# A change to a kernel

A Trainium2 kernel in Tile. Each change is traced through the code before it is run; then its result is given, and at the end why.

## The inputs

From the reference program:

~~~python
D_MODEL = 1024
BATCH = 1
SEQ = 512
DEPTH = 4
CHUNK = 64
N_MIXERS = 3
EPS = 1e-6
POOL_WINDOWS = (2, 4, 8, 16)
N_POOL_GROUPS = len(POOL_WINDOWS)
POOL_GROUP = D_MODEL // N_POOL_GROUPS
SB_HEAD_DIM = 64
SB_HEADS = D_MODEL // SB_HEAD_DIM
Q_BLOCK = 128
S5_GROUP = 16
S5_GROUPS = D_MODEL // S5_GROUP
S5_STATE = 64
S5_DT_MIN = 1e-3
S5_DT_MAX = 1e-1
MEM_LEN = 256
XA_HEADS = 4
XA_HEAD_DIM = D_MODEL // XA_HEADS
D_FF = ((8 * D_MODEL // 3 + 127) // 128) * 128
CONV_WIDTH = 3
N_POOL_LAYERS = (DEPTH + 2) // 3
N_SB_LAYERS = (DEPTH + 1) // 3
N_S5_LAYERS = DEPTH // 3
DEPTH_2 = 2
D_MIX = D_MODEL
N_GROUPS = 4
GROUP_WIDTH = D_MIX // N_GROUPS
HEAD_DIM = 64
GROUP_HEADS = GROUP_WIDTH // HEAD_DIM
MLA_Q_LORA = D_MODEL // 4
MLA_KV_LORA = D_MODEL // 8
MLA_NOPE = HEAD_DIM
MLA_ROPE = HEAD_DIM // 2
MLA_V = HEAD_DIM
ROPE_BASE = 10000.0
DIFF_QK = HEAD_DIM // 2
IDX_HEADS = 8
IDX_DIM = 32
TOPK_MAX = 256
NUM_BUCKETS = 32
MAX_DISTANCE = 128
NORM_EPS = 1e-6
NEG = -1e30
def setup_inputs(seed=0):
    out = dict(first_inputs(seed))
    for name, value in second_inputs(seed + 1).items():
        if name != "x":
            out[name + "_2"] = value
    return out
def setup_inputs(seed=0):
    import zlib
    import numpy as np
    out = dict(_drawn_inputs(seed))
    spreads = {}
    factors = {'s5_a_re': 8.0,
     's5_a_im': 2.996,
     's5_log_dt': 3.078,
     's5_b_re': 3.983,
     's5_b_im': 4.035,
     's5_c_re': 4.004,
     's5_c_im': 4.049,
     'xa_norm_g': 8.0,
     'mem_norm_g': 7.109,
     'ffn_conv_b': 3.369,
     'mla_qa_g_2': 8.0,
     'mla_kva_g_2': 8.0,
     'diff_lambda_2': 4.036,
     'diff_subln_g_2': 3.488}
    for name, (base, spread) in spreads.items():
        noise = np.random.default_rng([zlib.crc32(name.encode()), seed]).standard_normal(out[name].shape)
        drawn = base * np.exp(spread * noise) if base else spread * noise
        out[name] = __import__('jax').numpy.asarray(drawn.astype(out[name].dtype))
    for name, factor in factors.items():
        out[name] = (out[name] * factor).astype(out[name].dtype)
    return out
~~~

## The kernel

This version passes the check below. Parts that the changes do not touch are left out, as marked.

~~~python
import math
from contextlib import ExitStack
import concourse.bass as bass
import concourse.tile as tile
from concourse import mybir
F32 = mybir.dt.float32
F32R = mybir.dt.float32r
BF16 = mybir.dt.bfloat16
I32 = mybir.dt.int32
AF = mybir.ActivationFunctionType
ALU = mybir.AluOpType
PSUM = bass.MemoryType.PSUM
DRAM = bass.MemoryType.DRAM
D, S, MEM, DEPTH, DFF = 1024, 512, 256, 4, 2816
EPS = 1e-6
NEG = -1e30
KB = D // 128
NB = S // 128
FB = DFF // 128
WINDOWS = (2, 4, 8, 16)
VEC = {}
def _vec(name, n):
    VEC[name] = (sum(c for _, c in VEC.values()), n)
for _l in range(DEPTH):
    for _n in ("mixg", "xag", "memg", "ffng"):
        _vec(f"{_n}{_l}", 8)
    for _k in range(3):
        _vec(f"cw{_l}_{_k}", 2 * FB)
    _vec(f"cb{_l}", 2 * FB)
for _j in range(2):
    _vec(f"poolsc{_j}", 8)
# ... lines 32 to 35 left out
    for _k in range(3):
        _vec(f"cv{_j}_{_k}", 2)
_vec("fin", 8)
_vec("fing", 8)
NVEC = sum(c for _, c in VEC.values())
# ... lines 41 to 54 left out
class Ker:
    def __init__(self, ctx, tc, I, out, dbg=None, upto=99):
        self.ctx, self.tc, self.nc, self.I, self.out, self.dbg, self.upto = ctx, tc, tc.nc, I, out, dbg, upto
        nc = self.nc
        P = lambda name, **k: ctx.enter_context(tc.tile_pool(name=name, bufs=1, **k))
        self.cp = P("const")
        self.wp = P("w")
        self.ap_ = P("act")
        self.tp = P("tmp")
        self.psp = P("ps", space=PSUM)
        self.dp = P("dram", space=DRAM)
        self.vec = self.cp.tile([128, NVEC], F32, name="vec")
# ... lines 67 to 75 stand in the diff
        nc.vector.memset(self.ones[:, 2:3], 1.0 / 128)
        nc.vector.memset(self.ones[:, 3:4], 1.0)
    def v(self, name, i):
        o, n = VEC[name]
        assert i < n
        return self.vec[:, o + i:o + i + 1]
    def T(self, shape=(128, 512), dt=F32, bufs=8, tag="t", name="t"):
        return self.tp.tile(list(shape), dt, tag=tag, name=name, bufs=bufs)
    def A(self, shape=(128, 2, 512), dt=F32R, name="a"):
        return self.ap_.tile(list(shape), dt, tag="a", name=name, bufs=18)
    def acc(self, shape=(128, 512), name="acc"):
        return self.psp.tile(list(shape), F32, tag="acc", name=name, bufs=3)
    def pops(self, shape=(128, 512), name="po"):
        return self.psp.tile(list(shape), F32, tag="po", name=name, bufs=1)
    def zps(self, shape=(128, 512), name="z"):
        return self.psp.tile(list(shape), F32, tag="z", name=name, bufs=2)
    def trps(self, shape=(128, 512), name="tr"):
        return self.psp.tile(list(shape), F32, tag="tr", name=name, bufs=2)
    def split(self, hi, lo, src, g=None):
        nc = self.nc
        if g is None:
            nc.scalar.activation(hi, src, AF.Copy)
            nc.vector.tensor_sub(lo, src, hi.bitcast(F32))
        else:
            nc.scalar.activation(hi, src, AF.Copy, scale=g)
            nc.vector.scalar_tensor_tensor(lo, src, g, hi.bitcast(F32), op0=ALU.mult, op1=ALU.subtract)
    def wload(self, ap, n):
        raw = self.wp.tile([128, 1024], F32, tag="wr", name="wr", bufs=2)
        hi = self.wp.tile([128, 1024], F32R, tag="wh", name="wh", bufs=3)
        lo = self.wp.tile([128, 1024], F32R, tag="wl", name="wl", bufs=3)
        self.nc.sync.dma_start(raw[:, :n], ap)
        self.split(hi[:, :n], lo[:, :n], raw[:, :n])
        return hi, lo
    def mm3(self, ps, w, x, first, last):
        t = self.nc.tensor
        t.matmul(ps, w[0], x[0], start=first, stop=False)
        t.matmul(ps, w[0], x[1], start=False, stop=False)
        t.matmul(ps, w[1], x[0], start=False, stop=last)
    def lin(self, ps, wname, m, xs, k0=0):
        W = self.I[wname]
        n = len(xs)
        for p in range(0, n, 8):
            c = min(8, n - p)
            hi, lo = self.wload(W[m][:, (k0 + p) * 128:(k0 + p + c) * 128], c * 128)
            for i in range(c):
                s = slice(i * 128, (i + 1) * 128)
                x = xs[p + i]
                self.mm3(ps, (hi[:, s], lo[:, s]), (x[:, 0, :], x[:, 1, :]), p + i == 0, p + i == n - 1)
    def sumsq(self, blocks):
# ... lines 125 to 127 left out
        for i, b in enumerate(blocks):
# ... lines 129 to 132 left out
            else:
                sq.append(t)
        return sq
    def rsq(self, sq, col, n=S, ncol=1):
        nc = self.nc
        nb = n // 128
        ps = self.trps([128, nb], name="rps")
# ... lines 140 to 148 left out
    def bcast(self, rt, n=S, tag="rb"):
        nc = self.nc
        ps = self.trps([128, n], name="rbps")
        for b in range(n // 128):
            nc.tensor.transpose(ps[:, b * 128:(b + 1) * 128], rt[:, b:b + 1].to_broadcast([128, 128]), self.ident)
        rb = self.T((128, n), tag=tag, name=tag, bufs=2 if tag == "rb" else 1)
        nc.scalar.activation(rb, ps, AF.Copy)
        return rb
    def norm(self, blocks, colname=0):
        sq = self.sumsq(blocks)
        rt = self.rsq(sq, self.ones[:, colname:colname + 1])
        return rt, self.bcast(rt)
    def splits(self, blocks, gname):
        out = []
        for k, b in enumerate(blocks):
            x = self.A(name="xs")
            self.split(x[:, 0, :], x[:, 1, :], b, self.v(gname, k))
            out.append(x)
        return out
    bg = None
    def tick(self, n=1):
        for _ in range(n):
            if self.bg is not None and next(self.bg, 0) == 0:
                self.bg = None
    def dump(self, name, blocks=None):
# ... lines 174 to 218 stand in the diff
            pss = [self.acc([128, 2, 256], name="vps") for _ in range((nb + 1) // 2)]
            for kp in range(2):
                hi, lo = self.wload(self.I[wname][i0 + 2 * q + kp], 1024)
                for k in range(4):
                    kk = kp * 4 + k
                    c = slice(k * 256, (k + 1) * 256)
                    for b in range(nb):
                        t = slice(b * 128, (b + 1) * 128)
                        self.mm3(pss[b // 2][:, b % 2, :], (xs[kk][:, 0, t], xs[kk][:, 1, t]), (hi[:, c], lo[:, c]),
# ... lines 228 to 238 stand in the diff
            if 0 < k < KB - 1:
                nc.gpsimd.tensor_add(sq[0], sq[0], t)
            else:
                sq.append(t)
        rt = self.rsq(sq, self.ones[:, 0:1], n=MEM)
        self.rtm = self.cp.tile([128, 2], F32, name="rtm")
        nc.vector.tensor_copy(self.rtm, rt[:, :2])
        self.rbm = self.bcast(rt, n=MEM, tag="rbm")
    def mem_kv(self, l, kvp):
        nc = self.nc
        K = lambda name, shape: self.T(shape, tag="kvt", name=name, bufs=2)
        ms = []
        for k in range(KB):
            mt = K("mt", (128, MEM))
            nc.sync.dma_start(mt, self.I["mem"][:, k, :])
            if k % 2 == 0:
                x = self.A((128, 2, 2, MEM), name="mx")
            self.split(x[:, k % 2, 0, :], x[:, k % 2, 1, :], mt, self.v(f"memg{l}", k))
            ms.append(x[:, k % 2])
        kt = kvp.tile([128, KB, 2, MEM], F32R, tag="kt", name="kt")
        vt = kvp.tile([128, 2, 2, D], F32R, tag="vt", name="vt")
        def work():
            for mp in range(KB // 2):
                ps = self.acc([128, 2, MEM], name="kps")
                for i in range(2):
                    hi, lo = self.wload(self.I["xa_wk"][l * 8 + 2 * mp + i], 1024)
                    for k in range(KB):
# ... lines 266 to 280 stand in the diff
        _, rb = self.norm(self.h)
        os_ = []
        with self.tc.tile_pool(name=f"xa{l}", bufs=1) as mp:
            def queries(hd):
                qs = []
                for i in range(2):
                    ps = self.acc(name="qps")
                    self.lin(ps, "xa_wq", l * 8 + hd * 2 + i, xs)
                    t = self.T(name="qf")
                    nc.vector.tensor_mul(t, ps, rb)
                    q = self.A(name="q")
                    self.split(q[:, 0, :], q[:, 1, :], t)
                    qs.append(q)
                return qs
            def attend(hd, qs):
                probs = []
                for bp in range(2):
                    z = self.zps([128, 2, MEM], name="xz")
                    for i in range(2):
                        b = 2 * bp + i
                        t = slice(b * 128, (b + 1) * 128)
                        for d in range(2):
                            kk = hd * 2 + d
                            self.mm3(z[:, i, :], (qs[d][:, 0, t], qs[d][:, 1, t]), (kt[:, kk, 0, :], kt[:, kk, 1, :]),
# ... lines 305 to 308 left out
                    p = mp.tile([128, 2, MEM], F32, tag="p", name="p", bufs=4)
# ... lines 310 to 315 left out
                    probs.append(p)
                pts = []
                for mb in range(2):
# ... lines 319 to 322 left out
                    pt = mp.tile([128, 2, S], F32R, tag="pt", name="pt", bufs=2)
                    self.split(pt[:, 0, :], pt[:, 1, :], tr)
                    pts.append(pt)
                for d in range(2):
                    ps = self.pops(name="ops")
                    c = hd * 256 + d * 128
                    for mb in range(2):
                        self.mm3(ps, (vt[:, mb, 0, c:c + 128], vt[:, mb, 1, c:c + 128]),
                                 (pts[mb][:, 0, :], pts[mb][:, 1, :]), mb == 0, mb == 1)
                    o = self.A(name="o")
                    self.split(o[:, 0, :], o[:, 1, :], ps)
                    os_.append(o)
            q = [queries(0), queries(1)]
            attend(0, q[0])
            q.append(queries(2))
            attend(1, q[1])
            q.append(queries(3))
# ... lines 340 to 342 left out
    def project(self, xs, wname, m0, k0=0):
        for m in range(KB):
            ps = self.acc(name="wps")
            self.lin(ps, wname, m0 + m, xs, k0)
            self.nc.vector.tensor_add(self.h[m], ps, self.h[m])
    def ffn(self, l):
        nc = self.nc
        xs = self.splits(self.h, f"ffng{l}")
        _, rb = self.norm(self.h)
        def up(i):
            cs = []
            for part in range(2):
                m = part * FB + i
                ps = self.acc(name="ups")
                self.lin(ps, "ffn_w_up", l * 2 * FB + m, xs)
                u = self.T((128, 2 + S), name="u")
                nc.gpsimd.memset(u[:, 0:2], 0.0)
                nc.vector.tensor_mul(u[:, 2:], ps, rb)
                c = self.T(name="c")
                nc.scalar.activation(c, u[:, 2:], AF.Identity, scale=self.v(f"cw{l}_2", m), bias=self.v(f"cb{l}", m))
                nc.vector.scalar_tensor_tensor(c, u[:, 1:1 + S], self.v(f"cw{l}_1", m), c, op0=ALU.mult, op1=ALU.add)
                nc.vector.scalar_tensor_tensor(c, u[:, 0:S], self.v(f"cw{l}_0", m), c, op0=ALU.mult, op1=ALU.add)
                cs.append(c)
# ... lines 366 to 368 left out
            x = self.A(name="hid")
            self.split(x[:, 0, :], x[:, 1, :], p)
# ... lines 371 to 373 left out
            self.project(hid, "ffn_w_down", l * 8, k0)
        a = [up(i) for i in range(0, 8)]
        b = [up(i) for i in range(8, 12)]
        down(a, 0)
        b += [up(i) for i in range(12, 16)]
        c = [up(i) for i in range(16, 19)]
# ... lines 380 to 386 stand in the diff
        with self.tc.tile_pool(name="sb", bufs=1) as mp:
            one = self.ones[:, 3:4]
# ... lines 389 to 395 stand in the diff
                for part in range(2):
                    ps = self.acc(name="qkps")
                    self.lin(ps, "sb_wqk", part * 8 + pr, xs)
                    t = mp.tile([128, S], F32, tag="qk", name="qk", bufs=4)
                    nc.vector.tensor_mul(t, ps, rb)
                    qk.append(t)
                return qk
            def attend(pr, qk):
                q, k = qk
                po = self.pops()
                for hd in range(2):
                    rows = slice(hd * 64, hd * 64 + 64)
                    head = pr * 2 + hd
                    for qb in range(NB):
                        n = 128 * (qb + 1)
                        z = self.zps([128, n], name="sz")
                        nc.tensor.matmul(z, q[rows, qb * 128:n], k[rows, :n], start=True, stop=False)
                        nc.tensor.matmul(z[:, n - 128:], self.identb, self.sbmask, start=False, stop=True)
# ... lines 414 to 417 left out
                        pc = mp.tile([128, S + 1], F32, tag="pc", name="pc", bufs=2)
                        nc.gpsimd.memset(pc[:, n:n + 1], 1.0)
                        nc.vector.tensor_tensor_scan(pc[:, :n][:, ::-1], om[:, ::-1], one.to_broadcast([128, n]), 1.0,
                                                     op0=ALU.mult, op1=ALU.mult)
                        nc.gpsimd.tensor_mul(beta, beta, pc[:, 1:n + 1])
                        tr = self.trps([128, n], name="atp")
                        for kb in range(qb + 1):
                            c = slice(kb * 128, (kb + 1) * 128)
                            nc.tensor.transpose(tr[:, c], beta[:, c], self.ident)
                        at = self.T((128, n), name="at")
                        nc.vector.tensor_copy(at, tr)
                        for kb in range(qb + 1):
                            c = slice(kb * 128, (kb + 1) * 128)
                            nc.tensor.matmul(po[rows, qb * 128:n], vts[kb][:, head * 64:head * 64 + 64], at[:, c],
                                             start=kb == 0, stop=kb == qb)
                o = self.A(name="o")
                self.split(o[:, 0, :], o[:, 1, :], po)
                os_.append(o)
# ... lines 436 to 443 stand in the diff
        V = nc.vector
        self.msc = self.dp.tile([8, 128, 1024], F32, name="msc")
        self.osc = self.dp.tile([8, 128, 8, 128], F32, name="osc")
        self.tfin = self.dp.tile([8, 128, 1024], F32, name="tfin")
        self.tsc = self.dp.tile([64, 16, 240], F32, name="tsc")
        fsc = self.dp.tile([512, 128], F32, name="fsc")
# ... lines 450 to 452 left out
        with self.tc.tile_pool(name="s5p", bufs=1) as mp:
            X = {}
            for n in ("a_re", "a_im", "dt"):
                X[n] = mp.tile([128, 32], F32, name="s5" + n)
                nc.sync.dma_start(X[n], self.I["s5_" + n])
            M = 12582912.0
            def expm1(src, n):
# ... lines 460 to 463 left out
                V.tensor_scalar(k, x, 1.0 / math.log(2.0), M, op0=ALU.mult, op1=ALU.add)
                V.tensor_scalar_add(k, k, -M)
                V.scalar_tensor_tensor(x, k, -0.693359375, x, op0=ALU.mult, op1=ALU.add)
                V.scalar_tensor_tensor(x, k, 2.12194440e-4, x, op0=ALU.mult, op1=ALU.add)
                c = [1.0 / math.factorial(i) for i in range(9)]
                V.tensor_scalar(p, x, c[8], c[7], op0=ALU.mult, op1=ALU.add)
                V.tensor_mul(p, p, x)
                for i in range(6, 0, -1):
                    V.scalar_tensor_tensor(p, p, c[i], x, op0=ALU.add, op1=ALU.mult)
                sI = mp.tile([128, n], I32, tag="e4", name="s")
                V.tensor_scalar(sI, k, 127.0, 8388608.0, op0=ALU.add, op1=ALU.mult)
# ... lines 475 to 478 left out
                V.scalar_tensor_tensor(p, sf, -1.0, p, op0=ALU.add, op1=ALU.add)
                return p, e
            _, dt = expm1(X["dt"], 32)
# ... lines 482 to 485 left out
            mult = [1, 2, 3, 4, 5, 6, 7, 8, 16, 32, 64, 128, 256]
            NM = len(mult)
            ang = mp.tile([128, NM, 32], F32, name="ang")
            mag = mp.tile([128, 8, 32], F32, name="mag")
            for i, m in enumerate(mult):
# ... lines 491 to 493 left out
            yield
# ... lines 495 to 497 left out
            yield
# ... lines 499 to 503 left out
            V.tensor_scalar(sn, af, 1.0 / (2 * math.pi), M, op0=ALU.mult, op1=ALU.add)
# ... lines 505 to 508 left out
            for c in (c1, c2, c3):
                V.scalar_tensor_tensor(af, sn, -c, af, op0=ALU.mult, op1=ALU.add)
# ... lines 511 to 514 left out
            V.tensor_scalar(sn, y2, sc[6], sc[5], op0=ALU.mult, op1=ALU.add)
            V.tensor_mul(sn, sn, y2)
            for i in range(4, 0, -1):
                V.scalar_tensor_tensor(sn, sn, sc[i], y2, op0=ALU.add, op1=ALU.mult)
            V.scalar_tensor_tensor(sn, sn, 1.0, af, op0=ALU.add, op1=ALU.mult)
            yield
            cc = [(-1) ** i / f(2 * i) for i in range(8)]
            V.tensor_scalar(cm, y2, cc[7], cc[6], op0=ALU.mult, op1=ALU.add)
            V.tensor_mul(cm, cm, y2)
            for i in range(5, 0, -1):
                V.scalar_tensor_tensor(cm, cm, cc[i], y2, op0=ALU.add, op1=ALU.mult)
            V.scalar_tensor_tensor(cm, cm, 1.0, sn, op0=ALU.add, op1=ALU.mult)
# ... lines 527 to 533 left out
            pr = mp.tile([128, 9, 32], F32, name="pr")
            pi = mp.tile([128, 9, 32], F32, name="pi")
            V.memset(pr[:, 0, :], 1.0)
            V.memset(pi[:, 0, :], 0.0)
            V.tensor_mul(pr[:, 1:9, :], ex, cos3[:, 0:8, :])
# ... lines 539 to 607 left out
            for pc in range(4):
# ... lines 609 to 661 left out
                for f in range(4):
# ... lines 663 to 669 left out
                    nc.scalar.activation(tp.rearrange("p g (i j) -> p g i j", i=16),
                                         t8.rearrange("p g (j i) -> p g i j", i=16), AF.Copy)
                    nc.sync.dma_start(self.tfin[pc * 2 + f // 2][:, (f % 2) * 512:(f % 2 + 1) * 512],
                                      tp.rearrange("p g x -> p (g x)"))
                    yield
    def s5_tables(self, mp):
        V = self.nc.vector
        self.tbs = []
        for pc in range(4):
            gs = slice(pc * 8, pc * 8 + 8)
# ... lines 680 to 695 left out
            self.tbs.append(tb)
            yield
    def s5_setup(self):
        yield from self.s5_params()
        self.s5ctx = ExitStack()
        mp = self.s5ctx.enter_context(self.tc.tile_pool(name="s5", bufs=1))
        yield from self.s5_tables(mp)
    def s5_mixer(self, l, kvwork):
        nc = self.nc
        V = nc.vector
        usc = self.dp.tile([D, 8, 64], F32, name="usc")
        ysc = self.dp.tile([D, 8, 64], F32, name="ysc")
        with self.s5ctx:
            _, rb = self.norm(self.h)
            for k in range(KB):
                u = self.T((128, 8, 64), name="u5")
                V.scalar_tensor_tensor(u[:, ::-1, :].rearrange("p j c -> p c j"),
                                       self.h[k].rearrange("p (c j) -> p c j", j=8),
                                       self.v(f"mixg{l}", k), rb.rearrange("p (c j) -> p c j", j=8),
                                       op0=ALU.mult, op1=ALU.mult)
                nc.sync.dma_start(usc[k * 128:(k + 1) * 128], u)
            for pc in range(4):
                ms = []
                for hf in range(2):
                    m = self.A((128, 4, 2, 128), F32, name="wm")
                    nc.sync.dma_start(m, self.msc[pc * 2 + hf].rearrange("p (g r q) -> p g r q", g=4, r=2))
                    ms.append(m)
                U = self.A((128, 16, 64), F32, name="U")
                nc.sync.dma_start(U, usc[pc * 256:(pc + 1) * 256].rearrange("(g i) j c -> (i j) g c", i=16))
                gs = slice(pc * 8, pc * 8 + 8)
# ... lines 726 to 729 left out
                vp = [self.zps([128, 8, 64], name="vp") for _ in range(2)]
                for hf in range(2):
                    m = ms[hf]
                    for gl in range(4):
                        for g2 in range(2):
                            rows = slice(64 * g2, 64 * g2 + 64)
                            for r in range(2):
                                nc.tensor.matmul(vp[r][rows, hf * 4 + gl, :], m[:, gl, r, rows],
                                                 U[:, hf * 8 + gl * 2 + g2, :], start=True, stop=True)
                Sx = self.A((128, 2, 8, 64), F32, name="Sx")
# ... lines 740 to 747 left out
                Wx = self.A((128, 2, 512), F32, name="Wx")
                for r in range(2):
                    V.tensor_tensor_scan(Wx[:, r, :], rh.rearrange("p g c -> p (g c)"),
                                         Sx[:, r].rearrange("p g c -> p (g c)"), 0.0, op0=ALU.mult, op1=ALU.add)
                W4 = Wx.rearrange("p r (g c) -> p r g c", c=64)
                X = self.A((128, 2, 8, 64), F32, name="X")
                nc.gpsimd.memset(X[:, :, :, 0:1], 0.0)
                up, dn = slice(0, 64), slice(64, 128)
# ... lines 756 to 767 left out
                yp = [self.trps([128, 8, 64], name="yp") for _ in range(2)]
                for hf in range(2):
                    o = self.A((128, 8, 128), F32, name="wo")
                    nc.sync.dma_start(o, self.osc[pc * 2 + hf])
                    T8 = self.A((128, 8, 128), F32, name="T8")
                    nc.sync.dma_start(T8, self.tfin[pc * 2 + hf].rearrange("p (g q) -> p g q", g=8))
                    for g in range(8):
                        y = yp[g % 2][:, hf * 4 + g // 2, :]
                        nc.tensor.matmul(y, T8[:, g, :], U[:, hf * 8 + g, :], start=True, stop=False)
                        nc.tensor.matmul(y, o[:, g, :], X[:, g % 2, hf * 4 + g // 2, :], start=False, stop=True)
                for g2 in range(2):
                    ys = self.T((128, 8, 64), name="ys")
# ... lines 780 to 786 stand in the diff
                nc.sync.dma_start(y, ysc[k * 128:(k + 1) * 128])
                x = self.A(name="yx")
                pm = lambda a: a.rearrange("p (c j) -> p c j", j=8)
                src = y.rearrange("p j c -> p c j")
                nc.scalar.activation(pm(x[:, 0, :]), src, AF.Copy)
                V.tensor_sub(pm(x[:, 1, :]), src, pm(x[:, 0, :]).bitcast(F32))
                xs.append(x)
            for m in range(KB):
                pg = self.acc(name="pg")
                self.lin(pg, "s5_w_glu", KB + m, xs)
                sg = self.T(name="sg")
                nc.scalar.activation(sg, pg, AF.Sigmoid)
                pv = self.acc(name="pv")
                self.lin(pv, "s5_w_glu", m, xs)
                V.tensor_mul(sg, sg, pv)
                nc.gpsimd.tensor_add(self.h[m], self.h[m], sg)
    def bias_tiles(self, bp):
# ... lines 804 to 806 left out
        nc.sync.dma_start(tb, self.I["rel_bias"])
        rs = self.T((12, 512), name="rs0")
        rs1 = self.T((12, 128), name="rs1")
        for dst, c0, n in ((rs, 0, 512), (rs1, 512, 128)):
            oh = self.T((32, n), name="oh")
            nc.sync.dma_start(oh, self.I["onehot"][:, c0:c0 + n])
            ps = self.zps([12, n], name="rps")
# ... lines 814 to 817 left out
        nc.sync.dma_start(flip, self.I["flip"])
        yield
        for hh in range(12):
            t = self.T(name="tz")
            nc.sync.dma_start(t, bass.AP(tensor=rsc.tensor, offset=rsc.offset + hh * 640, ap=[[1, 128], [1, 512]]))
            ps = self.zps(name="fps")
            nc.tensor.matmul(ps, flip, t, start=True, stop=True)
            b = self.T(name="bz")
            nc.scalar.activation(b, ps, AF.Copy)
            nc.gpsimd.memset(b[0:64, 448:512], NEG)
            nc.sync.dma_start(self.bsc[hh], b)
            yield
# ... lines 830 to 833 left out
    def consts2(self, bp):
# ... lines 835 to 837 left out
        mk = self.T((128, 128), name="mk")
        nc.sync.dma_start(mk, self.I["cmask"])
        self.cmask = bp.tile([128, 128], BF16, name="cmaskb")
        nc.vector.tensor_copy(self.cmask, mk)
        self.blk64 = bp.tile([128, 2], F32, name="blk64")
        nc.sync.dma_start(self.blk64, self.I["blk64"])
        lt = self.T((128, 2, 4, 32), name="lt")
        src = self.I["diff_lambda"]
        nc.sync.dma_start(lt.rearrange("p a b c -> p (a b c)"),
                          bass.AP(tensor=src.tensor, offset=src.offset, ap=[[0, 128], [1, 256]]))
        pr = self.T((128, 2, 2, 32), name="lpr")
        nc.vector.tensor_mul(pr, lt[:, :, 0::2, :], lt[:, :, 1::2, :])
        sm = self.T((128, 2, 2), tag="r8", name="lsm", bufs=2)
        nc.vector.tensor_reduce(sm, pr, axis=mybir.AxisListType.X, op=ALU.add)
# ... lines 852 to 856 left out
    def pv(self, po, rows, qb, p, v, n):
        nc = self.nc
        tr = self.trps([128, n], name="atp")
        for kb in range(qb + 1):
            c = slice(kb * 128, (kb + 1) * 128)
            nc.tensor.transpose(tr[:, c], p[:, c], self.ident)
        at = self.T((128, n), name="at")
        nc.scalar.activation(at, tr, AF.Copy)
        for kb in range(qb + 1):
            c = slice(kb * 128, (kb + 1) * 128)
            nc.tensor.matmul(po[rows, qb * 128:n], v(kb), at[:, c], start=kb == 0, stop=kb == qb)
    def biased_exp(self, z, bias, sm, n):
        nc = self.nc
        e = self.T((128, n), name="be")
        nc.vector.tensor_tensor_reduce(e, z, bias, -1.0, 3e38, op0=ALU.add, op1=ALU.min, accum_out=sm[:, 0:1])
# ... lines 872 to 874 left out
    def diff_attn(self, j, bq, bk, vbc, ob):
        nc = self.nc
        for pr in range(2):
            po = self.pops()
            for hl in range(2):
                head = pr * 2 + hl
                bias = [self.bias(head * 2 + m) for m in range(2)]
                for qb in range(NB):
                    n = 128 * (qb + 1)
                    es = []
                    for m in range(2):
                        rows = slice(hl * 64 + m * 32, hl * 64 + m * 32 + 32)
                        z = self.zps([128, n], name="dz")
                        nc.tensor.matmul(z, bq[rows, pr, qb * 128:n], bk[rows, pr, :n], start=True, stop=True)
                        sm = self.T((128, 8), tag="sm", name="dsm", bufs=6)
                        es.append((self.biased_exp(z, bias[m][:, 512 - n:], sm, n), sm))
# ... lines 891 to 893 left out
                    nc.vector.scalar_tensor_tensor(e0, e0, s0[:, 2:3], e1, op0=ALU.mult, op1=ALU.subtract)
                    self.pv(po, slice(hl * 64, hl * 64 + 64), qb, e0,
# ... lines 896 to 916 left out
    def mla(self, j, qh, kh, va, oa):
        nc = self.nc
        for pr in range(2):
            po = self.pops()
# ... lines 921 to 962 left out
    def dsa(self, j, cq, ck, vbc, sel, oc):
        nc = self.nc
        for pr in range(2):
            po = self.pops()
            for hl in range(2):
                head = pr * 2 + hl
                rows = slice(hl * 64, hl * 64 + 64)
                bt = self.bias(8 + head)
                for qb in range(NB):
# ... lines 972 to 977 left out
                    z = self.zps([128, n], name="cz")
                    nc.tensor.matmul(z, cq[rows, pr, qb * 128:n], ck[rows, pr, :n], start=True, stop=True)
# ... lines 980 to 982 left out
                    self.pv(po, rows, qb, e, lambda kb: vbc[:, kb, 256 + head * 64:256 + head * 64 + 64], n)
                    yield
            nc.scalar.activation(oc[:, pr, :], po, AF.Copy)
    def second(self, bp):
# ... lines 987 to 990 left out
        o1, _ = VEC["fin"]
        o2, _ = VEC["ng0"]
        V.tensor_mul(gg, self.vec[:, o1:o1 + 8], self.vec[:, o2:o2 + 8])
        for j in range(2):
            xs = []
            if j == 0:
                for k in range(KB):
                    x = self.A(name="xs")
                    self.split(x[:, 0, :], x[:, 1, :], self.h[k], gg[:, k:k + 1])
                    xs.append(x)
# ... lines 1001 to 1003 left out
                for k in range(KB):
# ... lines 1005 to 1008 left out
                    else:
                        sq2.append(t)
# ... lines 1011 to 1022 left out
                rb = self.bcast(rt)
                for k in range(KB):
                    V.scalar_tensor_tensor(self.h[k], self.h[k], self.v("fin", k), rb1, op0=ALU.mult, op1=ALU.mult)
            else:
                xs = self.splits(self.h, f"ng{j}")
                rt, rb = self.norm(self.h)
            self.mixer2(j, xs, rt, rb, bp)
            self.dump(f"m2_{j}")
        _, rb = self.norm(self.h)
        for k in range(KB):
            t = self.T(name="fo")
            V.scalar_tensor_tensor(t, self.h[k], self.v("fing", k), rb, op0=ALU.mult, op1=ALU.mult)
            nc.sync.dma_start(self.out[:, k, :], t)
    def mixer2(self, j, xs, rt, rb, bp):
# ... lines 1037 to 1040 left out
        def tick(n):
            for g in list(gens[:n]):
                if next(g, 0) == 0:
                    gens.remove(g)
        def blk(name, dst=None, scale=None, n=3):
            ps = self.acc(name="ps2")
            self.lin(ps, "w_in", j * len(WIN) + WINI[name], xs)
            if dst is None:
                dst = self.T(name="b2")
            if scale is None:
                V.tensor_mul(dst, ps, rb)
            else:
                V.scalar_tensor_tensor(dst, ps, scale, rb, op0=ALU.mult, op1=ALU.mult)
            for _ in range(n):
# ... lines 1055 to 1068 left out
        self.ixp = bp
        gens.append(self.dsa_select(j, qi, ki, wt, sel))
        bq, bk = F("bq"), F("bk")
        for i in range(2):
            blk(f"b_q{i}", bq[:, i, :], 32 ** -0.5, 2)
        for i in range(2):
            blk(f"b_k{i}", bk[:, i, :], None, 2)
# ... lines 1076 to 1082 stand in the diff
            yield from mla_rest()
            yield from dsa_rest()
        st = {}
        def mla_rest():
            oa = st["oa"] = F("oa")
            yield from self.mla(j, st["qh"], st["kh"], st["va"], oa)
        def dsa_rest():
            oc = st["oc"] = F("oc")
            while len(gens) > 1 and gens[0] is not att:
                yield
            yield from self.dsa(j, st["cq"], st["ck"], vbc, sel, oc)
        att = attention()
        gens.append(att)
        cqs, sqs = [], []
        for i in range(2):
# ... lines 1098 to 1100 left out
            sqs.append(sq)
            x = self.A(name="cqx")
            self.split(x[:, 0, :], x[:, 1, :], t, self.v(f"qag{j}", i))
            cqs.append(x)
# ... lines 1105 to 1107 left out
        nc.sync.dma_start(qtab, self.I["qtab"])
        V.tensor_mul(qtab, qtab, rbq)
        hi, lo = self.wload(self.I["mla_w_uq"][j], 1024)
        qh = st["qh"] = [self.A((128, 2, 512), F32, name="qh") for _ in range(2)]
        for m in range(4):
            ps = self.acc(name="uqps")
            for k in range(2):
                c = slice((m * 2 + k) * 128, (m * 2 + k + 1) * 128)
                self.mm3(ps, (hi[:, c], lo[:, c]), (cqs[k][:, 0, :], cqs[k][:, 1, :]), k == 0, k == 1)
# ... lines 1117 to 1120 left out
        x = self.A(name="ckx")
        self.split(x[:, 0, :], x[:, 1, :], t, self.v(f"kvag{j}", 0))
        rk = self.rsq([sq], self.ones[:, 2:3])
        rbk = self.bcast(rk)
        hi, lo = self.wload(self.I["mla_w_ukv"][j], 512)
        kh = st["kh"] = [self.A((128, 2, 512), F32, name="kh") for _ in range(2)]
        for m in range(2):
            ps = self.acc(name="ukps")
            c = slice(m * 128, (m + 1) * 128)
            self.mm3(ps, (hi[:, c], lo[:, c]), (x[:, 0, :], x[:, 1, :]), True, True)
            for i in range(2):
                rows = slice(64 * i, 64 * i + 64)
                V.tensor_mul(kh[m][0:64, i, :], ps[rows], rbk[rows])
        va = st["va"] = F("va", (128, 4, 256))
        for b2 in range(2):
            ps = self.acc([128, 2, 256], name="vaps")
            for i in range(2):
                b = 2 * b2 + i
                tk = slice(b * 128, (b + 1) * 128)
                self.mm3(ps[:, i, :], (x[:, 0, tk], x[:, 1, tk]), (hi[:, 256:512], lo[:, 256:512]), True, True)
                nc.scalar.activation(va[:, b, :], ps[:, i, :], AF.Copy, scale=rk[:, b:b + 1])
        KB_ = blk("KB")
        up = slice(64, 128)
        ct = F("ktab")
        nc.sync.dma_start(ct[up], self.I["ktab"])
# ... lines 1146 to 1158 left out
        for gname in ("b", "a", "c"):
            gt = self.A((128, 2, 512), F32, name="gate")
# ... lines 1161 to 1165 left out
        def finish(gname, i, o):
            p = self.T(name="yp")
            nc.gpsimd.tensor_mul(p, o[:, i, :], gates[gname][:, i, :])
            y = self.A(name="y")
            self.split(y[:, 0, :], y[:, 1, :], p)
            ys[gname, i] = y
        for i in range(2):
            c = blk(f"d_c{i}")
            hh = blk(f"d_h{i}")
            u = self.T((128, 2 + S), name="u")
# ... lines 1176 to 1178 left out
            nc.scalar.activation(cv, u[:, 2:], AF.Copy, scale=self.v(f"cv{j}_2", i))
            V.scalar_tensor_tensor(cv, u[:, 1:1 + S], self.v(f"cv{j}_1", i), cv, op0=ALU.mult, op1=ALU.add)
            V.scalar_tensor_tensor(cv, u[:, 0:S], self.v(f"cv{j}_0", i), cv, op0=ALU.mult, op1=ALU.add)
            ps = self.acc(name="ps2")
            self.lin(ps, "w_in", j * len(WIN) + WINI[f"d_b{i}"], xs)
            V.tensor_mul(c, ps, rb)
# ... lines 1185 to 1189 left out
            y = self.A(name="y")
            self.split(y[:, 0, :], y[:, 1, :], p)
            ys["d", i] = y
        while gens:
            tick(2)
        for gname, o in (("b", ob), ("a", st["oa"]), ("c", st["oc"])):
            for i in range(2):
                finish(gname, i, o)
        self.project([ys[g, i] for g in ("d", "b", "a", "c") for i in range(2)], "w_out", j * 8)
    def first(self):
        nc = self.nc
# ... lines 1201 to 1225 stand in the diff
                self.dump(f"mix{l}")
                if self.upto <= 3 * l + 1:
                    return
                self.cross_attention(l, kt, vt)
                self.dump(f"xa{l}")
                if l == 1:
                    self.bg = self.s5_setup()
# ... lines 1233 to 1248 left out
def body(tc, I, out, dbg=None, upto=99):
    with ExitStack() as ctx:
        Ker(ctx, tc, I, out, dbg, upto).run()
def prep(inputs):
# ... lines 1253 to 1256 left out
    def fm(w):
        w = np.asarray(w)
        K, M = w.shape
        return w.reshape(K // 128, 128, M // 128, 128).transpose(2, 1, 0, 3).reshape(M // 128, 128, K)
    def tm(w):
        w = np.asarray(w)
        K, M = w.shape
        return w.reshape(2, 4, 128, M // 256, 256).transpose(3, 0, 2, 1, 4).reshape(M // 256 * 2, 128, 1024)
    out["x"] = g["x"][0].T.reshape(8, 128, S).transpose(1, 0, 2)
    out["mem"] = g["mem"][0].T.reshape(8, 128, MEM).transpose(1, 0, 2)
    vec = np.zeros((128, NVEC), np.float32)
    def put(name, a):
        o, n = VEC[name]
        vec[:, o:o + n] = col(a)
    for l in range(DEPTH):
        put(f"mixg{l}", g["mix_norm_g"][l])
        put(f"xag{l}", g["xa_norm_g"][l])
        put(f"memg{l}", g["mem_norm_g"][l])
        put(f"ffng{l}", g["ffn_norm_g"][l])
        for k in range(3):
            put(f"cw{l}_{k}", g["ffn_conv_w"][l, k])
        put(f"cb{l}", g["ffn_conv_b"][l])
    for j in range(2):
        put(f"poolsc{j}", g["pool_scale"][j])
        put(f"ng{j}", g["norm_g_2"][j])
        put(f"qag{j}", g["mla_qa_g_2"][j])
        put(f"kvag{j}", g["mla_kva_g_2"][j])
        put(f"subg{j}", np.concatenate([g["diff_subln_g_2"][j]] * 2))
        for k in range(3):
            put(f"cv{j}_{k}", g["conv_w_2"][j, k])
    put("fin", g["final_norm_g"])
    put("fing", g["final_g_2"])
    out["vec"] = vec
    out["ident"] = np.eye(128, dtype=np.float32)
    ic = np.zeros((128, 64), np.float32)
    for gi, win in enumerate(WINDOWS):
        ic[:, 16 * gi:16 * gi + win] = win / np.arange(1, win + 1, dtype=np.float32)
    out["icnt"] = ic
    i = np.arange(128)
    out["sbmask"] = np.where(i[None, :] < i[:, None], 0.0, -30000.0).astype(np.float32)
    pw = g["pool_w"].reshape(2, 2, 2, 2, 128, 2, 128)
    out["pool_w"] = pw.transpose(0, 1, 4, 2, 5, 3, 6).reshape(4, 128, 1024)
    w = g["sb_w_qkv"][0]
    out["sb_wqk"] = fm(w[:, :2048])
    out["sb_wv"] = tm(w[:, 2048:])
    out["sb_wo"] = fm(g["sb_w_o"][0])
    out["xa_wq"] = np.concatenate([fm(a) for a in g["xa_wq"]])
    out["xa_wk"] = np.concatenate([fm(a[:, :D]) for a in g["xa_wkv"]])
    out["xa_wv"] = np.concatenate([tm(a[:, D:]) for a in g["xa_wkv"]])
# ... lines 1306 to 1326 left out
    for l in range(2):
# ... lines 1328 to 1331 left out
        z = np.zeros((D, 56), np.float32)
# ... lines 1333 to 1342 left out
        blocks.append(fm(np.concatenate(cols, axis=1)))
# ... lines 1344 to 1359 left out
    half = 16
# ... lines 1361 to 1385 left out
def kernel(**inputs):
# ... lines 1387 to 1390 left out
    arrays, I = {}, {}
    for name, a in prep(inputs).items():
        arrays[f"in_{name}_dram"] = a
        I[name] = nc.dram_tensor(f"in_{name}_dram", a.shape, mybir.dt.from_np(a.dtype), kind="ExternalInput").ap()
# ... lines 1395 to 1400 left out
~~~

## The check

Each version is built for the chip and then run in the instruction-level simulator with its race detector on. The run must end, and the outputs must be finite and agree with the reference within bounds. A version can fail by a data race, a semaphore race, a deadlock, NaN or inf, wrong values, a read of memory that it has not written, or a refusal by the build. The simulator fills memory that was never written with NaN and refuses most reads of bytes that still belong to an earlier tile. Tile gives a tile its slot at its first write; tiles of one tag take their slots in the order in which the code first writes them, while other ready work may be reordered; a deadlock over slots is found when the kernel is built. The race detector takes semaphore waits and drains, with what follows from them, as order. Queue order serves between TensorE's matmuls and transposes, except in the row-tile case below; on another engine it does not order a compute instruction's write after an earlier compute instruction's read, whatever the distance. It also counts as data races, when nothing orders them, two engines on one PSUM bank and 32-partition quadrant, reads included; two matmuls from different row tiles of one tiling mode into one bank and quadrant; and two Pool instructions in which different Q7 cores both read or both write the same 16 partitions, the cores being counted from each operand's start partition. A wait on an engine's compute instruction covers its earlier compute instructions. Most reads of SBUF or PSUM bytes last written under another tensor's name are refused, padding included.

## Change 1, to the kernel above

~~~diff
--- before.py
+++ after.py
@@ -67,9 +67,11 @@
         self.ident = self.cp.tile([128, 128], F32, name="ident")
         self.ones = self.cp.tile([128, 4], F32, name="ones")
         self.h = [self.cp.tile([128, 512], F32, name=f"h{k}") for k in range(KB)]
-        nc.sync.dma_start(self.vec, I["vec"])
+        nc.sync.dma_start(self.vec[:, :32], I["vec"][:, :32])
         for k in range(KB):
             nc.sync.dma_start(self.h[k], I["x"][:, k, :])
+            if k % 2:
+                self.pool_raw(0, k // 2)
         nc.sync.dma_start(self.ident, I["ident"])
         nc.vector.memset(self.ones[:, 0:1], 1.0 / 1024)
         nc.vector.memset(self.ones[:, 1:2], 1.0 / 256)
@@ -174,45 +176,57 @@
         if self.dbg is not None and name in self.dbg:
             for k, b in enumerate(blocks or self.h):
                 self.nc.sync.dma_start(self.dbg[name][:, k, :], b)
-    def pool_mixer(self, l, j):
-        nc = self.nc
-        _, rb = self.norm(self.h)
+    pool_w = {}
+    def pool_raw(self, j, g):
+        raw = self.T((128, 512), name="pw")
+        self.nc.sync.dma_start(raw, self.I["pool_w"][j * 2 + g // 2][:, (g % 2) * 512:(g % 2 + 1) * 512])
+        self.pool_w[j, g] = raw
+    def pool_mixer(self, l, j, kv):
+        nc = self.nc
         with self.tc.tile_pool(name=f"pool{l}", bufs=1) as mp:
-            for half in range(2):
-                hi, lo = self.wload(self.I["pool_w"][j * 2 + half], 1024)
-                for g2 in range(2):
-                    g = half * 2 + g2
+            pss = []
+            xs = []
+            for g in range(4):
+                if (j, g) not in self.pool_w:
+                    self.pool_raw(j, g)
+                w = mp.tile([128, 2, 512], F32R, tag="pw", name="pw", bufs=2)
+                self.split(w[:, 0, :], w[:, 1, :], self.pool_w[j, g])
+                xs = []
+                for k in range(2):
+                    x = self.A(name="px")
+                    self.split(x[:, 0, :], x[:, 1, :], self.h[2 * g + k], self.v(f"mixg{l}", 2 * g + k))
+                    xs.append(x)
+                for m in range(2):
+                    ps = (self.zps if g < 1 else self.acc)(name="plps")
+                    for k in range(2):
+                        c = slice((m * 2 + k) * 128, (m * 2 + k + 1) * 128)
+                        self.mm3(ps, (w[:, 0, c], w[:, 1, c]), (xs[k][:, 0, :], xs[k][:, 1, :]), k == 0, k == 1)
+                    pss.append(ps)
+                if g == 0:
+                    _, rb = self.norm(self.h)
+                    next(kv, 0)
+                for m in range(2):
+                    kb = 2 * g + m
                     win = WINDOWS[g]
-                    xs = []
-                    for k in range(2):
-                        kb = 2 * g + k
-                        hn = mp.tile([128, 16 + S], F32, tag="hn", name="hn", bufs=3)
-                        nc.gpsimd.memset(hn[:, :16], 0.0)
-                        nc.vector.tensor_mul(hn[:, 16:], self.h[kb], rb)
-                        cur, w = hn, 1
-                        while w < win:
-                            nxt = mp.tile([128, 16 + S], F32, tag="ws", name="ws", bufs=3)
-                            if 2 * w < win:
-                                nc.gpsimd.memset(nxt[:, :16], 0.0)
-                            (nc.vector if w == 1 else nc.gpsimd).tensor_add(
-                                nxt[:, 16:], cur[:, 16:], cur[:, 16 - w:16 + S - w])
-                            cur, w = nxt, 2 * w
-                        nc.vector.tensor_mul(cur[:, 16:16 + win], cur[:, 16:16 + win], self.icnt[:, 16 * g:16 * g + win])
-                        p = mp.tile([128, S], F32, tag="pp", name="pp", bufs=2)
-                        nc.vector.scalar_tensor_tensor(p, cur[:, 16:], 1.0 / win, hn[:, 16:], op0=ALU.mult,
-                                                       op1=ALU.subtract)
-                        x = self.A(name="px")
-                        self.split(x[:, 0, :], x[:, 1, :], p, self.v(f"mixg{l}", kb))
-                        xs.append(x)
-                    for m in range(2):
-                        ps = self.zps(name="plps")
-                        for k in range(2):
-                            c = ((g2 * 2 + m) * 2 + k) * 128
-                            self.mm3(ps, (hi[:, c:c + 128], lo[:, c:c + 128]), (xs[k][:, 0, :], xs[k][:, 1, :]),
-                                     k == 0, k == 1)
-                        kb = 2 * g + m
-                        nc.vector.scalar_tensor_tensor(self.h[kb], ps, self.v(f"poolsc{j}", kb), self.h[kb],
-                                                       op0=ALU.mult, op1=ALU.add)
+                    hn = mp.tile([128, 16 + S], F32, tag="hn", name="hn", bufs=3)
+                    nc.gpsimd.memset(hn[:, :16], 0.0)
+                    nc.vector.scalar_tensor_tensor(hn[:, 16:], pss[kb], self.v(f"poolsc{j}", kb), rb, op0=ALU.mult,
+                                                   op1=ALU.mult)
+                    nc.gpsimd.tensor_sub(self.h[kb], self.h[kb], hn[:, 16:])
+                    cur, w_ = hn, 1
+                    while w_ < win:
+                        nxt = mp.tile([128, 16 + S], F32, tag="ws", name="ws", bufs=2)
+                        if 2 * w_ < win:
+                            nc.gpsimd.memset(nxt[:, :16], 0.0)
+                        (nc.vector if w_ <= 2 else nc.gpsimd).tensor_add(
+                            nxt[:, 16:], cur[:, 16:], cur[:, 16 - w_:16 + S - w_])
+                        cur, w_ = nxt, 2 * w_
+                    nc.vector.tensor_mul(cur[:, 16:16 + win], cur[:, 16:16 + win], self.icnt[:, 16 * g:16 * g + win])
+                    nc.vector.scalar_tensor_tensor(self.h[kb], cur[:, 16:], 1.0 / win, self.h[kb], op0=ALU.mult,
+                                                   op1=ALU.add)
+                    next(kv, 0)
+            for _ in kv:
+                pass
     def tok_major(self, xs, wname, i0, ncols, ntok, put):
         nb = ntok // 128
         for q in range(ncols // 256):
@@ -228,11 +242,12 @@
                                  kk == 0 and b % 2 == 0, kk == 7 and b % 2 == 1)
             for b in range(nb):
                 put(pss[b // 2][:, b % 2, :], b, q * 256, 256)
+            yield
     def mem_norm(self):
         nc = self.nc
         sq = []
         for k in range(KB):
-            mt = self.T((128, MEM), name="mt")
+            mt = self.T((128, MEM), name="mt", tag="kvt", bufs=2)
             nc.sync.dma_start(mt, self.I["mem"][:, k, :])
             t = self.T((128, MEM), name="msq", tag="sq", bufs=2)
             nc.scalar.activation(t, mt, AF.Square)
@@ -266,15 +281,18 @@
                         s = slice(k * 128, (k + 1) * 128)
                         self.mm3(ps[:, i, :], (hi[:, s], lo[:, s]), (ms[k][:, 0, :], ms[k][:, 1, :]), k == 0,
                                  k == KB - 1)
+                if mp == 0 and l == 0:
+                    self.mem_norm()
                 t = K("kf", (128, 2, MEM))
                 nc.vector.tensor_mul(t, ps, self.rbm[:, None, :].to_broadcast([128, 2, MEM]))
                 self.split(kt[:, 2 * mp:2 * mp + 2, 0, :], kt[:, 2 * mp:2 * mp + 2, 1, :], t)
+                yield
             def put(ps, b, c0, n):
                 t = K("vf", (128, n))
                 nc.scalar.activation(t, ps, AF.Copy, scale=self.rtm[:, b:b + 1])
                 self.split(vt[:, b, 0, c0:c0 + n], vt[:, b, 1, c0:c0 + n], t)
-            self.tok_major(ms, "xa_wv", l * 8, D, MEM, put)
-        return kt, vt, work
+            yield from self.tok_major(ms, "xa_wv", l * 8, D, MEM, put)
+        return kt, vt, work()
     def cross_attention(self, l, kt, vt):
         nc = self.nc
         xs = self.splits(self.h, f"xag{l}")
@@ -380,7 +398,7 @@
         down(b, 8)
         c += [up(i) for i in range(19, 22)]
         down(c, 16)
-    def sb_attention(self, l):
+    def sb_attention(self, l, kvwork):
         nc = self.nc
         xs = self.splits(self.h, f"mixg{l}")
         rt, rb = self.norm(self.h)
@@ -389,7 +407,8 @@
             vts = [self.A((128, D), F32, name="v") for _ in range(NB)]
             def put(ps, b, c0, n):
                 nc.scalar.activation(vts[b][:, c0:c0 + n], ps, AF.Copy, scale=rt[:, b:b + 1])
-            self.tok_major(xs, "sb_wv", 0, D, S, put)
+            for _ in self.tok_major(xs, "sb_wv", 0, D, S, put):
+                pass
             os_ = []
             def queries(pr):
                 qk = []
@@ -436,8 +455,11 @@
             qk = queries(0)
             for pr in range(8):
                 nxt = queries(pr + 1) if pr < 7 else None
+                next(kvwork, 0)
                 attend(pr, qk)
                 qk = nxt
+            for _ in kvwork:
+                pass
             self.project(os_, "sb_wo", 0)
     def s5_params(self):
         nc = self.nc
@@ -780,7 +802,8 @@
                     nc.scalar.activation(ys, yp[g2], AF.Gelu_apprx_tanh)
                     nc.sync.dma_start(
                         ysc[pc * 256:(pc + 1) * 256].rearrange("(g t i) j c -> t (i j) g c", t=2, i=16)[g2], ys)
-            kvwork()
+            for _ in kvwork:
+                pass
             xs = []
             for k in range(KB):
                 y = self.T((128, 8, 64), name="y5")
@@ -1076,7 +1099,8 @@
         vbc = bp.tile([128, NB, 512], F32, tag="vbc", name="vbc")
         def put(ps, b, c0, n):
             nc.scalar.activation(vbc[:, b, c0:c0 + n], ps, AF.Copy, scale=rt[:, b:b + 1])
-        self.tok_major(xs, "w_in_v", j * 4, 512, S, put)
+        for _ in self.tok_major(xs, "w_in_v", j * 4, 512, S, put):
+            pass
         ob = F("ob")
         def attention():
             yield from self.diff_attn(j, bq, bk, vbc, ob)
@@ -1201,25 +1225,25 @@
         self.mhalf = self.cp.tile([128, 16], F32, name="mhalf")
         nc.vector.memset(self.mhalf, -0.5)
         self.icnt = self.cp.tile([128, 64], F32, name="icnt")
-        nc.sync.dma_start(self.icnt, self.I["icnt"])
         self.identb = self.cp.tile([128, 128], BF16, name="identb")
         nc.vector.tensor_copy(self.identb, self.ident)
-        mk = self.T((128, 128), name="mk")
-        nc.sync.dma_start(mk, self.I["sbmask"])
         self.sbmask = self.cp.tile([128, 128], BF16, name="sbmask")
-        nc.vector.tensor_copy(self.sbmask, mk)
         with self.tc.tile_pool(name="kv", bufs=1) as kvp:
-            self.mem_norm()
             for l in range(DEPTH):
                 if self.upto <= 3 * l:
                     return
                 kt, vt, kvwork = self.mem_kv(l, kvp)
-                if l != 2:
-                    kvwork()
+                if l == 0:
+                    nc.sync.dma_start(self.vec[:, 32:], self.I["vec"][:, 32:])
+                    nc.sync.dma_start(self.icnt, self.I["icnt"])
                 if l % 3 == 0:
-                    self.pool_mixer(l, l // 3)
+                    self.pool_mixer(l, l // 3, kvwork)
+                    if l == 0:
+                        mk = self.T((128, 128), name="mk")
+                        nc.sync.dma_start(mk, self.I["sbmask"])
+                        nc.vector.tensor_copy(self.sbmask, mk)
                 elif l % 3 == 1:
-                    self.sb_attention(l)
+                    self.sb_attention(l, kvwork)
                 else:
                     self.tick(99)
                     self.s5_mixer(l, kvwork)
~~~

### Trace

1. The hunks in diff order:
- `__init__`: loads 32 `vec` columns early and places four `pool_raw(0, g)` tiles in tag "t" (8 slots).
- `pool_mixer`: rewritten. It multiplies raw h by the weights first, scales and pools afterwards, and pulls a generator `kv`. It touches "pw", "hn", "ws", "a", "z" and "acc".
- `tok_major`: becomes a generator.
- `mem_norm`: `mt` moves to "kvt", and the call moves inside step 1 of the layer-0 kv work.
- `mem_kv`: returns a generator.
- `sb_attention`: pulls `kvwork` once per pair.
- s5 and `mixer2`: drain their generators.
- `first`: reorders the loads, and kv work no longer runs before the mixer.

2. Are the `vec` columns written before they are read? VEC starts mixg0 0-7, xag0 8-15, memg0 16-23, ffng0 24-31. `mem_kv(0)` reads memg0 and the pool splits read mixg0, both below 32. `poolsc0` lies above 32, and `self.vec[:, 32:]` is loaded before `pool_mixer` is called. `icnt` is loaded there too. `sbmask` is written after layer 0 and first read at layer 1. All closed.

3. Does the pool algebra hold? Old: h + sc·W(g·(avg(h·rb) − h·rb)). W acts over channels, while rb and the window act over time, so they commute. New: hn = sc·(W g h)·rb, then h −= hn, then h += avg(hn).
- Group 0: splits read h[0], h[1], and `norm` reads all of h before any update.
- Group 3: its splits read h[6], h[7], which only group 3 alters.
- `pss[kb]` with kb = 2g+m matches append order, two per group.
- For win=2 the loop makes one `nxt` with no memset, and later reads start at column 16. For win=16, nxt for w=1,2,4 has zeroed heads, and w=8 is final.
The values agree.

4. Are the weight columns right? `pool_raw` takes 512 columns at (g%2)*512 of row j*2+g//2, and c=(m*2+k)*128 inside. The old offset was ((g2*2+m)*2+k)*128, which is g2*512 plus the same. Equal. `pool_w` is a class dict, but within one build layer 0 is filled by `__init__` and layer 3 by the loop.

5. Slots in layer 0: "t" holds four raw tiles of eight. Group 0 takes both "z" slots. Later groups take two of three "acc" slots, and the kv step takes one more, evacuated in the same step. `rbm` and `rtm` are made in `mem_norm` before `t = K("kf"...)` uses `rbm`. "kvt" holds tiles that are each read once and released. In tag "a" there are four `mx` plus a few pairs of `px`. No cycle.

6. GpSimd operands: `tensor_sub(self.h[kb], self.h[kb], hn[:, 16:])` is all SBUF. PSUM `pss[kb]` is read by VectorE as its only PSUM tensor. This is legal by the Trainium skill's page "PSUM — Partial Sum Buffer".

7. Layer 1 has a longer lifetime to count. `mem_kv` allocates `x = self.A(...)` when k is even, so four `mx` tiles in "a". Previously `kvwork()` ran before `sb_attention` and all four were released. Now they are read in every kv step, since each `mp` loops over all k and each `tok_major` q over all kk. There are 4 + 4 = 8 steps, so the last reader is step 8, which `next(kvwork, 0)` emits at pr=7.

8. Count tag "a" (18 slots) at layer 1: 4 `mx`, 8 `xs` from `splits`, 4 `vts`. That is 16. `xs` is last read by `queries(7)`, emitted at pr=6. `vts` is read by every attend.
- pr=0: `o` is tile 17.
- pr=1: `o` is tile 18.
- pr=2: `o` is tile 19, with none of the 18 released.
The old count was 12 + 6 = 18 after pr=5, and at pr=6 `queries(7)` came first and released xs, so it fitted exactly.

9. Can the scheduler run ahead to release something while o[2] waits? Two releases could serve: xs (needs both parts of `queries(7)`) or mx (needs kv step 8). Attend 2's `po` has one slot and stays held, because `self.split(o..., po)` cannot write. So attend 3's po matmuls are blocked, and every `at` tile of attend 3 stays held in "t".
- `queries(4)` can write, because pair 2's "qk" slots are free after its z matmuls. Kv step 4 can follow.
- `queries(5)` needs pair 3's qk slots, so all eight z rounds of attend 3.

10. The lines for beta and om are left out, so take the most generous case: they use no "t" slot. Attend 3 then makes 2×4 = 8 `at` tiles, exactly filling "t", and pair 3 is released. `queries(5)` and kv step 5 proceed. Attend 4 has no "t" slot for its first `at`, so `atp` fills the two "tr" slots and then stops; its later beta tiles stay held, and if beta has too few slots for them, its eight z rounds cannot finish and pair 4 stays held. `queries(6)` then fills two "acc" slots that `tensor_mul(t, ps, rb)` cannot drain for lack of "qk". Kv step 6 can use the third acc. `queries(7)` part 0 takes that third acc and cannot drain either. Part 1 has no acc, and neither have kv steps 7 and 8, since one tag's tiles are first written in code order. Neither xs nor mx is released. The circle is o[2] → slot in "a" → queries(7) or kv step 8 → acc → qk → attend 4 → `at` → po → o[2].

11. Remaining places: the s5 drain keeps its old position, and `mixer2` drains at once. In layer 3, kv interleaving holds four mx plus px pairs in "a", which is well within 18. The final `for _ in kvwork` in `sb_attention` comes too late to help pr=2.

12. Weighing: the pool rewrite, column split and moved norm close. The slot cycle in tag "a" at layer 1 does not depend on timing. Since slots are assigned at build, it should be met there before any run. The forecast is a deadlock over slots.

Verdict before the run: it deadlocks (chance of passing: 6 in 100).

### Result

The version deadlocked.

~~~text
DeadlockException: Deadlock detected!
Tile o_6000 (needed by I-6001, InstActivation from kernel.py::99) is waiting for a slot of tag 'a' of pool 'act' (bufs=18); all of that tag's slots are held by mx_4511, mx_4520, mx_4529, mx_4538, o_5426, o_5713, v_4616, v_4617, v_4618, v_4619, xs_4547, xs_4550, xs_4553, xs_4556, xs_4559, xs_4562, xs_4565, xs_4568.
Tile po_6134 (needed by I-6150, InstMatmult from kernel.py::450) is waiting for a slot of tag 'po' (without tag= or offset=, a tile's tag is its name) of pool 'ps' (bufs=1); all of that tag's slots are held by po_5847.
Tile pc_6449 (needed by I-6450, InstMemset from kernel.py::438) is waiting for a slot of tag 'pc' (without tag= or offset=, a tile's tag is its name) of pool 'sb' (bufs=2); all of that tag's slots are held by pc_6272, pc_6433.
Tile om_6269 (needed by I-6271, InstActivation from kernel.py::436) is waiting for a slot of tag 't' of pool 'tmp' (bufs=8); all of that tag's slots are held by at_6148, at_6165, at_6184, at_6205, at_6224, at_6241, at_6260, beta_6268.
Tile sz_6442 (needed by I-6443, InstMatmult from kernel.py::431) is waiting for a slot of tag 'z' of pool 'ps' (bufs=2); all of that tag's slots are held by sz_6265, sz_6426.
Tile qk_6612 (needed by I-6613, InstTensorTensor from kernel.py::419) is waiting for a slot of tag 'qk' (without tag= or offset=, a tile's tag is its name) of pool 'sb' (bufs=4); all of that tag's slots are held by qk_6034, qk_6067, qk_6321, qk_6354.
Tile qkps_6905 (needed by I-6912, InstMatmult from kernel.py::113) is waiting for a slot of tag 'acc' of pool 'ps' (bufs=3); all of that tag's slots are held by qkps_6581, qkps_6614, qkps_6872.
Tile wh_7165 (needed by I-7168, InstActivation from kernel.py::99) is waiting for a slot of tag 'wh' (without tag= or offset=, a tile's tag is its name) of pool 'w' (bufs=3); all of that tag's slots are held by wh_6907, wh_6940, wh_6970.
[cut]
~~~

## Trying a fix

Steps 7 to 10 found this fault: `o_6000` is o[2], and the 18 holders are four `mx`, eight `xs`, four `v`, `o_5426` and `o_5713`. The repair must emit all eight kv steps before attend 2; three per pair does so and keeps the interleaving.

~~~diff
--- before.py
+++ after.py
@@ -456,5 +456,6 @@
             for pr in range(8):
                 nxt = queries(pr + 1) if pr < 7 else None
-                next(kvwork, 0)
+                for _ in range(3):
+                    next(kvwork, 0)
                 attend(pr, qk)
                 qk = nxt
~~~

Six kv steps precede attend 1 and all eight precede attend 2, so the `mx` slots come free before o[2]. Tag "a" peaks at 18 with o[1] and again with o[5]; `queries(7)` frees `xs` before o[6]. Each kv step evacuates its own "acc" tile and needs no `attend` result, so code order fits. The remaining risk is a later fault in layer 3 or a value error that the refused build hid. Chance of passing: 86 in 100.

The patched version passed the check.

The run confirms that the build completes and the check passes, layer 3 included; nothing was run on a chip. The patch cures the fault: `mx` is no longer among the holders when o[2] needs its slot. "The repair must emit all eight kv steps before attend 2" is too strong: giving `o` its own tag with enough slots, if SBUF has the room, would also break the circle. Three steps per pair leave no kv work for pairs 3 to 7, so part of the spread is given up.

## Why change 1 failed

The rule is one slot per live tile: a tile that needs a slot waits until every access to one of the holders, write or read, has run, and a circle through such waits is refused at build. The deadlock message states it by listing each tag's holders. In the kernel before the change, `kvwork()` ran before `sb_attention`, so `mx` was already released there and tag "a" fitted.

On a chip. The build stops while the instructions are being ordered, so no program exists and nothing reaches a chip.

The trace in hindsight. The forecast was right. Steps 7 to 9 decided it: they find the last reader of `mx`, count the tag past 18 at the third `o`, and show what the wait of that `o` blocks. The message lists the same 18 holders.

One detail of step 5 is false: the "kvt" tiles are not each read once, since `split` reads its source twice, by `nc.scalar.activation` and by a VectorE instruction. Nothing in the forecast hangs on it. Step 2 says that `sbmask` is written after layer 0; the code writes it after layer 0's pool mixer, before its `cross_attention`, which is still before the first read at layer 1.

Step 10 assumed of left-out lines that "they use no "t" slot". The message shows beta and om in tag "t": seven `at` tiles and `beta_6268` hold it, and `om_6269` waits. The stall therefore already comes in the last round of attend 3, and the circle stands. Attend 4 gets no slot for its beta, so it writes no `atp`, and the two "tr" slots do not fill as step 10 has it.

The failing run did not test the pool rewrite closed in steps 2 to 6. The patched version carries it and passed the check.

To carry over. When work that ran before a loop becomes a generator pulled inside it, find the iteration that emits the last reader of its input tiles. Then add those tiles to the shared tag's live count at each iteration up to that one. Where the count passes the slots, ask whether a release can still run while the new tile waits; it is a deadlock only if none can.
